# A change to a kernel

A Trainium2 kernel in raw Bass. Each change is traced through the code before it is run; then its result is given, and at the end why.

## The inputs

From the reference program:

~~~python
D_MODEL = 1024
BATCH = 1
SEQ = 256
DEPTH = 1
HEAD_DIM = 64
N_MOBA_HEADS = 6
N_DIL_HEADS = 6
N_MEM_HEADS = 4
N_MEM = 256
MOBA_BLOCK = 256
MOBA_TOPK = 3
MOBA_QCHUNK = 128
DIL_PATTERNS = ((128, 1), (512, 4), (2048, 16))
DIL_BLOCK = 128
D_FF = 2816
CONV_WIDTH = 3
ROPE_THETA = 10000.0
EPS = 1e-6
N_BRANCHES = 3
MOBA_W = N_MOBA_HEADS * HEAD_DIM
DIL_W = N_DIL_HEADS * HEAD_DIM
MEM_W = N_MEM_HEADS * HEAD_DIM
IN_COLS = 3 * MOBA_W + 3 * DIL_W + MEM_W + N_BRANCHES * D_MODEL
DEPTH_2 = 2
CHUNK = 64
Q_BLOCK = 128
LN_EPS = 1e-5
DEEPNORM_ALPHA = (2 * DEPTH_2) ** 0.25
DEEPNORM_BETA = (8 * DEPTH_2) ** -0.25
FFN_RES = 0.5
H_A = 8
HD_A = 64
ROT_A = HD_A // 4
ROPE_THETA_2 = 500000.0
A_W = H_A * 2 * HD_A
H_B = 16
P_B = 64
D_INNER = H_B * P_B
G_B = 2
N_B = 128
CONV_B = 4
CONV_DIM = D_INNER + 2 * G_B * N_B
H_C = 16
HD_C = 64
C_W = H_C * HD_C
N_BRANCH = 3
BR_W = 1024
_SEGMENTS = (A_W, A_W, A_W, D_INNER, CONV_DIM, H_B, C_W, C_W, C_W, N_BRANCH * D_MODEL)
def setup_inputs(seed=0):
    out = dict(first_inputs(seed))
    for name, value in second_inputs(seed + 1).items():
        if name != "x":
            out[name + "_2"] = value
    return out
def setup_inputs(seed=0):
    import zlib
    import numpy as np
    out = dict(_drawn_inputs(seed))
    spreads = {}
    factors = {'mix_norm_g': 8.0,
     'mem_norm_g': 8.0,
     'moba_q_norm_g': 8.0,
     'moba_k_norm_g': 8.0,
     'dil_q_norm_g': 8.0,
     'dil_k_norm_g': 8.0,
     'mem_q_norm_g': 8.0,
     'mem_k_norm_g': 8.0,
     'ffn_norm_g': 3.871,
     'ffn_conv_b': 7.688,
     'gate_bias_2': 8.0,
     'diff_lambda_2': 6.242,
     'diff_subln_g_2': 33.284,
     'ssm_conv_b_2': 8.0,
     'ssm_A_log_2': 27.856,
     'ssm_D_2': 29.426,
     'ssm_norm_g_2': 26.473}
    for name, (base, spread) in spreads.items():
        noise = np.random.default_rng([zlib.crc32(name.encode()), seed]).standard_normal(out[name].shape)
        drawn = base * np.exp(spread * noise) if base else spread * noise
        out[name] = jnp.asarray(drawn.astype(out[name].dtype))
    for name, factor in factors.items():
        out[name] = (out[name] * factor).astype(out[name].dtype)
    return out
~~~

## The kernel

This version passes the check below. Parts that the changes do not touch are left out, as marked.

~~~python
from contextlib import ExitStack
import numpy as np
import concourse.bass as bass
from concourse import mybir
ALU = mybir.AluOpType
ACT = mybir.ActivationFunctionType
F32 = mybir.dt.float32
F32R = mybir.dt.float32r
I32 = mybir.dt.int32
AX_X = mybir.AxisListType.X
P = 128
D = 1024
TOK = 256
T = TOK // P
KD = D // P
FF = 2816
KF = FF // P
FFC = KF // 2
HD = 64
BANK = 512
# ... lines 21 to 28 stand in the diff
LN_EPS = 1e-5
SCALE = HD ** -0.5
# ... lines 31 to 39 left out
PAIRS = 8
BRANCH_TILES = (3, 3, 2)
MIX = dict(qa=0, ka=1024, va=2048, zb=3072, xbc=4096, dt=5632, qc=5648, kc=6672, vc=7696, gate=8720)
NH = 16
DH = 8
# ... lines 45 to 61 left out
def constants():
# ... lines 63 to 84 left out
    half = 8
# ... lines 86 to 98 left out
    def __init__(self, name, index, mode, srcs, act, pair, evacs=1):
        self.name, self.index, self.mode, self.srcs, self.act = name, index, mode, srcs, act
        self.pair, self.evacs = pair, evacs
# ... lines 102 to 107 left out
        c.slot0 = self.slot
# ... lines 109 to 121 left out
    return [[(s, i - lag) for s, lag in zip(stages, lags) if 0 <= i - lag < n]
            for i in range(n + max(lags))]
# ... lines 124 to 132 stand in the diff
                while done < len(beats) and done < rate * halves:
                    steps += beats[done]
                    done += 1
        prev = c
    return steps + [("drain", prev)], beats[done:]
def plan_block1(plan):
# ... lines 139 to 143 left out
    beats = [[("pair1", p), ("pair1", p + 1)] for p in range(0, PAIRS, 2)]
    beats += beats_of(2 * PAIRS, ("out1", "turn1", "score1"), (3, 2, 0))
    return head, beats
def plan_layer(plan):
    def a(name, n, pair, evacs=1, w="w_mix_in_2", act="xT"):
        return Chunk(name, n, "A", [(w, h, MIX.get(name, 0) + n * BANK) for h in range(2)], act, pair, evacs)
    def b(name, n, pair, w="w_mix_in_2", act="xT"):
# ... lines 151 to 154 left out
    ffn1 = plan.ffn({"index": 0})
    ffn1["after"] = list(plan.free)
    mix = [plan.chunk(j[0](j[1], j[2], i % 2, *j[3:])) for i, j in enumerate(jobs)]
# ... lines 158 to 164 left out
    ffn2 = plan.ffn({"index": 1})
    return ffn1, mix, out, ffn2
def with_splits(steps, end):
    all_ = []
    for step in steps:
        all_.append(step)
# ... lines 171 to 181 stand in the diff
    beats += [[("snorm", 0), ("snorm", 1)]]
    tail = beats_of(NH, ("osplit", "kout", "ksum", "ksoft", "kscore"), (4, 3, 2, 1, 0))
    tail[1].append(("bsplit", 0))
    tail[1].append(("bsplit", 1))
# ... lines 186 to 192 stand in the diff
    branch = [c for c in mix if c.name == "branch"]
    before(("dout", 2 * DH - 1), ("drain", z[0]))
    before(("drain", z[0]), ("sout", 1))
# ... lines 196 to 202 stand in the diff
    head1, beats1 = plan_block1(plan)
    branch1_slot0 = plan.slot
    plan.slot += 4
    out1 = [plan.chunk(Chunk("out1", n, "A", [("w_out", h, n * BANK) for h in range(2)], "mT", n)) for n in range(2)]
    ffn0 = plan.ffn({"index": None})
    start = (plan.slot, list(plan.free))
    ffn1, mix, out2, ffn2 = plan_layer(plan)
    SLOT_LAP = plan.slot - start[0]
# ... lines 211 to 217 left out
    with ctx:
        def sb(name, shape, dt=F32):
            return ctx.enter_context(nc.sbuf_tensor(name, shape, dt))
        def sem(name):
            return ctx.enter_context(nc.semaphore(name))
# ... lines 223 to 226 left out
        ring, ring_lo = both("ring", [P, SLOTS, SLOT])
        ring_hi = sb("ring_hi", [P, HIGHS, SLOT], F32R)
# ... lines 229 to 249 left out
        oA, xs = qa, ka
# ... lines 251 to 254 left out
        memT = wide[:, 16:24, :]
# ... lines 256 to 266 left out
        small = sb("small", [P, 256])
        cols = sb("cols", [P, 256])
        rows = sb("rows", [P, 2, P])
        bcast = sb("bcast", [P, 4 * HD + 3 * NH])
# ... lines 271 to 274 left out
        act_j = sb("act_j", [P, P])
        pos = sb("pos", [P, T], I32)
        ps = ctx.enter_context(nc.psum_tensor("ps", [P, 8, BANK], F32))
        S0, S1, TB, OB = 4, 5, 6, 7
# ... lines 279 to 281 left out
        ident, ones, after, from_on = (cst(n) for n in ("ident", "ones", "after", "from_on"))
# ... lines 283 to 285 left out
        multiplied, in_loaded, par1_loaded, par_loaded, rows1_loaded = (sem(n) for n in ("multiplied", "in_loaded", "par1_loaded", "par_loaded", "rows1_loaded"))
# ... lines 287 to 292 left out
        prob1_turned, prob1_copied, out1_ready, out1_copied, branch1_free = (sem(n) for n in ("prob1_turned", "prob1_copied", "out1_ready", "out1_copied", "branch1_free"))
        mixed1, q_turned, q_copied, k_turned, k_copied = (sem(n) for n in ("mixed1", "q_turned", "q_copied", "k_turned", "k_copied"))
        d_score, d_masked, d_peak, d_exp, d_w = (sem(n) for n in ("d_score", "d_masked", "d_peak", "d_exp", "d_w"))
        d_turned, d_copied, d_out, d_sq, d_norm = (sem(n) for n in ("d_turned", "d_copied", "d_out", "d_sq", "d_norm"))
        oa_turned, oa_copied, lam_arg, lam_exp, lam_ready = (sem(n) for n in ("oa_turned", "oa_copied", "lam_arg", "lam_exp", "lam_ready"))
        dt_ready, dt_arg, dt_log, dt_done, z_exp = (sem(n) for n in ("dt_ready", "dt_arg", "dt_log", "dt_done", "z_exp"))
        xbc_begun, xbc_exp, xbc_done, xs_turned, xs_copied = (sem(n) for n in ("xbc_begun", "xbc_exp", "xbc_done", "xs_turned", "xs_copied"))
        cb_ready, cb_masked, seg_built, seg_ready, seg_exp = (sem(n) for n in ("cb_ready", "cb_masked", "seg_built", "seg_ready", "seg_exp"))
        l_ready, y_ready, y_gated, y_sq, y_sum = (sem(n) for n in ("l_ready", "y_ready", "y_gated", "y_sq", "y_sum"))
# ... lines 302 to 312 stand in the diff
            return lap(L, k + 1, 6)
        CHAIN_LAP = 2000
        class Chain:
            def __init__(self, eng, s):
                self.eng, self.sem, self.n, self.L = eng, s, 0, None
            def link(self, ins):
                self.n += 1
                ins.then_inc(self.sem, 1)
# ... lines 321 to 328 left out
        def _(sp):
# ... lines 330 to 342 left out
            def load(L, s, src):
                w, half, c0 = src
# ... lines 345 to 395 left out
            with sp.Fori(0, LAYERS) as L:
# ... lines 397 to 402 left out
                at = ROWS2["gate_b"]
                sp.dma_start(rows[at:at + 24, 0, :], ins["gate_bias_2"][bass.ds(L, 1)].rearrange("l r (a b) -> (l r a) b", b=P)).then_inc(rows_loaded, 16)
                at = ROWS2["norm"]
                sp.dma_start(rows[at:at + 8, 0, :], row("ssm_norm_g_2")).then_inc(rows_loaded, 16)
                at = ROWS2["subln"]
# ... lines 408 to 429 left out
        def tiles(b):
            return ps[:, b, :].rearrange("p (f n) -> p f n", n=TOK)
        def wait_drained(eng, L, c):
            for b, n in c.need.items():
# ... lines 434 to 446 stand in the diff
                pe.matmul(out_, stat[0], mov[0], start=first, stop=False)
                pe.matmul(out_, stat[0], mov[1], start=False, stop=False)
                return pe.matmul(out_, stat[1], mov[0], start=False, stop=last)
# ... lines 450 to 476 stand in the diff
                    for j in js:
                        for side in range(2):
                            b = 2 * j + side
                            s = s0 + b
# ... lines 481 to 493 stand in the diff
                if before_down:
                    before_down()
                for b in range(4):
                    pe.wait_ge(drained[b], lap(L, f["free0"][b] + FFC // 2 + (b < 2), FREE_LAP[b]))
# ... lines 498 to 512 stand in the diff
                    for g in range(2):
                        for k in range(4):
# ... lines 515 to 539 left out
            def score1(u):
                p, qt, nk = u // 2, u % 2, keys1(u)
# ... lines 542 to 544 left out
                for m in range(2):
                    r = slice(HD * m, HD * (m + 1))
                    mm = pe.matmul(ps[:, S0 + m, (u % 2) * TOK:(u % 2) * TOK + nk], qT[r, p, qt * P:(qt + 1) * P],
# ... lines 548 to 561 left out
            def out1_of(u):
# ... lines 563 to 569 left out
                for m in range(2):
                    for k in range(nt):
                        v = V_COL[p] + HD * m
                        mm = pe.matmul(ps[HD * m:HD * (m + 1), OB, (u % 4) * P:(u % 4 + 1) * P], tok1[:, k, v:v + HD],
                                       wt[:, u % 2, (m * nt + k) * P:(m * nt + k + 1) * P],
                                       start=(k == 0), stop=(k == nt - 1))
# ... lines 576 to 584 stand in the diff
                    score1(step[1])
                elif step[0] == "turn1":
# ... lines 587 to 590 left out
            for c in head1[-2:]:
                wait_drained(pe, None, c)
            for j in range(4):
# ... lines 594 to 613 stand in the diff
            with pe.Fori(0, LAYERS) as L:
# ... lines 615 to 619 left out
                def dt():
                    pe.wait_ge(par_loaded, lap(L, 5 * 16, 5 * 16))
                    for t in range(T):
                        for k in range(KD):
                            for part in acts["xT"]:
                                mm = pe.matmul(ps[:, OB, t * NH:(t + 1) * NH], part[:, k, t * P:(t + 1) * P].bitcast(F32), dtw[:, k, :],
                                               start=(k == 0 and part is xT_hi), stop=(k == KD - 1 and part is xT_lo))
                    mm.then_inc(dt_ready, 1)
                def turn_qk(j):
# ... lines 629 to 640 left out
                def dscore(u):
                    h, qt = u // 2, u % 2
# ... lines 643 to 647 left out
                    for m in range(2):
                        r = slice(HD * m, HD * (m + 1))
                        mm = pe.matmul(ps[:, S0 + m, (u % 2) * TOK:(u % 2) * TOK + nk], qT[r, h, qt * P:(qt + 1) * P],
                                       kT[r, h, 0:nk], start=True, stop=True)
                    mm.then_inc(d_score, 1)
                def dturn(u):
# ... lines 654 to 662 left out
                def dout(u):
                    h, nt = u // 2, 1 + u % 2
                    pe.wait_ge(d_copied, lap(L, u + 1, 2 * DH))
                    if u == 0:
                        for n in (4, 5):
# ... lines 668 to 681 stand in the diff
                        for t in range(T):
                            tr = pe.transpose(ps[:, TB + j % 2, (2 * h + t) * P:(2 * h + t + 1) * P],
                                              oA[:, t, (2 * j + h) * P:(2 * j + h + 1) * P], ident)
# ... lines 685 to 703 left out
                def cb(g):
# ... lines 705 to 708 left out
                def sdecay(u):
# ... lines 710 to 770 left out
                attention = dict(turn_qk=turn_qk, dscore=dscore, dturn=dturn, dout=dout, turn_oa=turn_oa, turn_xs=turn_xs,
                                 cb=cb, sdecay=sdecay, sout=sout, snorm=snorm, kscore=kscore, ksum=ksum, kout=kout)
# ... lines 773 to 775 left out
                wait_xT(L, 5)
# ... lines 777 to 794 stand in the diff
        @block.scalar
        def _(act):
            chain = Chain(act, act_chain)
            def norm_cols(L, event, g, b, dst, hi):
                for t in range(T):
                    act.wait_ge(hat_turned, lap(L, 4 * event + 2 * t + 1, 12))
                    for k in range(4):
# ... lines 802 to 804 left out
                        elif b is None:
                            ins_ = act.activation(o, i, ACT.Copy, scale=g[:, k:k + 1])
                        else:
                            ins_ = act.activation(o, i, ACT.Identity, scale=g[:, k:k + 1], bias=b[:, k:k + 1])
# ... lines 809 to 819 stand in the diff
            def sigmoid(places, done):
# ... lines 821 to 825 left out
            def squares(src, event):
                for t in range(T):
# ... lines 828 to 831 left out
                    act.activation(wide[:, 4:8, :].rearrange("p a n -> p (a n)"), src[:, t, :], ACT.Square,
                                   accum_out=small[:, 64 + 2 * event + t:65 + 2 * event + t]).then_inc(sq_ready, 1)
# ... lines 834 to 844 stand in the diff
                down_splits(L, f)
            def ffn_conv(f):
                def up(it, js):
                    for j in js:
                        for side in range(2):
                            split(None, f["slot0"] + 2 * j + side + HIGHS, it)
                        act.wait_ge(multiplied, f["slot0"] + 2 * j + 2 + it * 4)
# ... lines 852 to 898 left out
            def score1(u):
                nk, at = keys1(u), (u % 4) * 16
# ... lines 901 to 907 left out
            def turn1(u):
# ... lines 909 to 911 left out
                act.activation(wt[:, u % 2, 0:2 * keys1(u)], ps[:, TB, 0:2 * keys1(u)], ACT.Copy).then_inc(prob1_copied, 1)
            def out1_of(u):
                act.wait_ge(out1_ready, u + 1)
                for place in (o1T, acts["o1T"][0]):
                    ins_ = act.activation(place[:, u // 2, (u % 2) * P:(u % 2 + 1) * P], ps[:, OB, (u % 4) * P:(u % 4 + 1) * P], ACT.Copy)
                ins_.then_inc(out1_copied, 1)
            for step in steps1:
# ... lines 919 to 925 stand in the diff
                    score1(step[1])
                elif step[0] == "turn1":
# ... lines 928 to 930 left out
            for j in range(4):
                split(None, branch1_slot0 + j + HIGHS)
                act.wait_ge(mixed1, j + 1)
                act.activation(xT_hi[:, 2 * j:2 * j + 2, :], mT[:, 2 * j:2 * j + 2, :], ACT.Copy).then_inc(m_hi, 1)
# ... lines 935 to 941 left out
            with act.Fori(0, LAYERS) as L:
# ... lines 943 to 1026 left out
                def turn_qk(j):
# ... lines 1028 to 1032 left out
                def dscore(u):
                    nk, at = P * (1 + u % 2), (u % 4) * 16
# ... lines 1035 to 1041 left out
                def dturn(u):
                    nk = P * (1 + u % 2)
                    act.wait_ge(d_turned, lap(L, u + 1, 2 * DH))
                    if u >= 2:
# ... lines 1046 to 1057 stand in the diff
                        act.wait_ge(lam_ready, lap(L, 1, 1))
                    for place in (qT, kT_r):
                        ins_ = act.activation(place[:, 2 * j:2 * j + 2, :], tiles(TB + j % 2), ACT.Copy, scale=small[:, 166:167])
                    ins_.then_inc(oa_copied, 1)
                def turn_xs(j):
                    act.wait_ge(xs_turned, lap(L, j + 1, 4))
                    act.activation(xs[:, :, 2 * j * P:(2 * j + 2) * P], tiles(TB + j % 2), ACT.Copy).then_inc(xs_copied, 1)
                def sdecay(u):
# ... lines 1066 to 1106 left out
                attention = dict(turn_qk=turn_qk, dscore=dscore, dturn=dturn, dout=dout, turn_oa=turn_oa, turn_xs=turn_xs,
                                 sdecay=sdecay, snorm=snorm, bsplit=bsplit, kscore=kscore, ksum=ksum, kout=kout, drain=drain)
# ... lines 1109 to 1114 left out
                split(L, mix[0].slot0 + 1)
                for step in mixed:
# ... lines 1117 to 1123 stand in the diff
                    split(L, slot)
                act.preload_act_table(ACT.Silu)
# ... lines 1126 to 1131 left out
        def _(dve):
# ... lines 1133 to 1135 left out
            def ask_root(L, ins_):
                ins_.then_inc(root_asked, 1)
                roots[0] += 1
# ... lines 1139 to 1147 stand in the diff
            def hidden_parts(L, f, it, j):
                k = bass.ds(it * 4 + 2 * j, 2)
                dve.tensor_copy(h2_hi[:, k, :], h2[:, k, :]).then_inc(h_hi, 1)
                dve.wait_ge(h_hi, lap(L, f["h0"] + j + 1, 2 * FFC) + it * 2)
                low(h2_lo[:, k, :], h2[:, k, :], h2_hi[:, k, :]).then_inc(h_lo, 1)
# ... lines 1153 to 1178 left out
                    dve.tensor_scalar(xhat[:, t, :], src[:, t, :], r, float(D) ** 0.5, ALU.mult, ALU.mult).then_inc(hat_ready, 1)
            def ffn_mul(L, f):
# ... lines 1181 to 1192 stand in the diff
                    up(it, range(2))
                up(FFC // 2, range(1))
                down_splits(L, f)
            def ffn_conv(f):
                def up(it, js):
                    for j in js:
# ... lines 1199 to 1201 left out
                        for tap in (1, 0):
# ... lines 1203 to 1205 left out
                            for side, dst in enumerate((act_s, conv_s)):
                                for ft in range(2):
                                    tile = it * 4 + (2 * j + ft + side * KF)
                                    o = dst[:, j, ft * TOK + s:(ft + 1) * TOK]
                                    ins_ = dve.scalar_tensor_tensor(
# ... lines 1211 to 1312 left out
            def peak(L, u, nk, per, masked, peak_):
                at = (u % 4) * 16
# ... lines 1315 to 1318 left out
            def score1(u):
                p, qt, nk = u // 2, u % 2, keys1(u)
# ... lines 1321 to 1331 left out
            def turn1(u):
                nk, at = keys1(u), (u % 4) * 16
# ... lines 1334 to 1336 left out
                for m in range(2):
                    e = ex[:, u % 2, m * nk:(m + 1) * nk]
                    ins_ = dve.tensor_scalar(e, e, small[:, at + 4 + m:at + 5 + m], None, ALU.mult)
                ins_.then_inc(prob1, 1)
            for step in steps1:
# ... lines 1342 to 1348 stand in the diff
                    turn1(step[1])
            for p in range(0, PAIRS, 2):
                dve.wait_ge(out1_copied, 2 * p + 4)
                low(acts["o1T"][1][:, p:p + 2, :], o1T[:, p:p + 2, :], acts["o1T"][0][:, p:p + 2, :]).then_inc(o1_split, 1)
            dve.wait_ge(gate_ready, 12)
            for j in range(4):
                b = 4 * (j % 2)
                dve.wait_ge(multiplied, branch1_slot0 + j + 1)
# ... lines 1357 to 1359 left out
                for r in range(3):
                    e = wide[:, 8 * r + 2 * j:8 * r + 2 * j + 2, :].rearrange("p a n -> p (a n)")
                    ins_ = dve.tensor_tensor(parts[r], bank(b + r), e, ALU.mult)
# ... lines 1363 to 1396 left out
            with dve.Fori(0, LAYERS) as L:
# ... lines 1398 to 1424 left out
                def drain(c):
# ... lines 1426 to 1446 left out
                    elif c.name == "xbc":
                        for j in range(2):
                            dve.wait_ge(xbc_begun, lap(L, 2 * c.index + j + 1, 6))
                            for s in (1, 2, 3):
                                for f in range(2):
                                    k = P + (3 - s) * N_XBC + 4 * c.index + 2 * j + f
                                    o = conv_s[:, j, f * TOK + s:(f + 1) * TOK]
                                    ins_ = dve.scalar_tensor_tensor(o, tiles(2 * p + j)[:, f, 0:TOK - s], cols[:, k:k + 1], o, ALU.mult, ALU.add)
# ... lines 1455 to 1471 left out
                    elif c.name == "branch":
# ... lines 1473 to 1475 left out
                        for j in range(2):
# ... lines 1477 to 1481 left out
                            if c.r:
                                dve.wait_ge(drained[b], lap(L, c.need[b] + 1, FREE_LAP[b]))
                                ins_ = dve.tensor_tensor(m, m, conv_s[:, j, :], ALU.add)
# ... lines 1485 to 1494 left out
                def dt():
# ... lines 1496 to 1500 left out
                    dve.tensor_reduce(small[:, 160:162], pr, AX_X, ALU.add).then_inc(lam_arg, 1)
# ... lines 1502 to 1504 left out
                    link(dve.tensor_tensor(small[:, 164:165], small[:, 163:164], small[:, 162:163], ALU.subtract))
                    link(dve.tensor_scalar(small[:, 166:167], cols[:, ROWS2["subln"]:ROWS2["subln"] + 1], small[:, 169:170], None, ALU.mult))
# ... lines 1507 to 1513 stand in the diff
                    link(dve.tensor_tensor(two(0), ps[:, OB, 0:T * NH].rearrange("p (t h) -> p t h", t=T), over_t(bcast[:, 256:272]), ALU.add))
                    sync()
# ... lines 1516 to 1520 left out
                def turn_qk(j):
# ... lines 1522 to 1524 left out
                def dscore(u):
                    qt = u % 2
# ... lines 1527 to 1535 left out
                def dturn(u):
                    nk, at = P * (1 + u % 2), (u % 4) * 16
                    dve.wait_ge(d_exp, lap(L, u + 1, 2 * DH))
# ... lines 1539 to 1541 left out
                    link(dve.reciprocal(small[:, at + 4:at + 6], small[:, at + 2:at + 4]))
                    sync()
                    link(dve.tensor_scalar(e0, e0, small[:, at + 4:at + 5], None, ALU.mult))
# ... lines 1545 to 1556 stand in the diff
                    low(qT_r[:, k, :], qT[:, k, :], kT_r[:, k, :]).then_inc(oa_split, 1)
                def bsplit(g):
                    k = slice(4 * g, 4 * g + 4)
                    dve.wait_ge(ob_hi, lap(L, g + 1, 2))
                    low(zT_lo[:, k, :], zT[:, k, :], xbc_r[:, k, :]).then_inc(ob_split, 1)
# ... lines 1562 to 1566 left out
                def cb(g):
                    dve.wait_ge(cb_ready, lap(L, g + 1, 2))
                    dve.tensor_tensor(cbm[:, g, :], ps[:, S0 + g, 0:CAUS], cst("causal"), ALU.mult).then_inc(cb_masked, 1)
                def sdecay(u):
# ... lines 1571 to 1576 left out
                    for t, r in enumerate((slice(0, TOK), slice(TOK, CAUS))):
                        ins_ = dve.scalar_tensor_tensor(lmat[:, u % 2, r], ex[:, u % 2, r], dts[:, 2, t * NH + u:t * NH + u + 1],
                                                        cbm[:, g, r], ALU.mult, ALU.mult)
                    ins_.then_inc(l_ready, 1)
                def sout(u):
# ... lines 1582 to 1588 stand in the diff
                        dve.tensor_tensor(zT[:, p, :], s, zT[:, p, :], ALU.mult).then_inc(y_gated, 1)
                def snorm(g):
                    dve.wait_ge(y_root, lap(L, g + 1, 2))
                    r = sm[:, g, 0:TOK]
                    for k in range(4 * g, 4 * g + 4):
                        w = cols[:, ROWS2["norm"] + k:ROWS2["norm"] + k + 1]
                        ins_ = dve.scalar_tensor_tensor(zT[:, k, :], zT[:, k, :], w, r, ALU.mult, ALU.mult)
                    ins_.then_inc(o_b, 1)
                def kscore(u):
# ... lines 1598 to 1604 left out
                    dve.scalar_tensor_tensor(z, ps[:, S0 + u % 2, 0:CAUS], SCALE, cst("strict_neg"), ALU.mult, ALU.add).then_inc(s_masked, 1)
                    dve.wait_ge(s_masked, lap(L, u + 1, NH))
                    dve.scalar_tensor_tensor(lmat[:, u % 2, :], z, -1.0, z, ALU.mult, ALU.max).then_inc(s_abs, 1)
                def ksoft(u):
                    dve.wait_ge(s_log, lap(L, u + 1, NH))
                    b = lmat[:, u % 2, :]
                    dve.scalar_tensor_tensor(b, sm[:, u % 2, 0:CAUS], 0.0, b, ALU.max, ALU.add).then_inc(s_soft, 1)
                def ksum(u):
# ... lines 1613 to 1619 stand in the diff
                ffn_mul(L, ffn1)
                turn_rows()
                layer_norm(0, ffn1["slot0"] + 3 * FFC, FFN_RES / ALPHA, ffn1["after"])
                split(L, mix[0].slot0 + 1)
                for step in mixed:
# ... lines 1625 to 1631 stand in the diff
                    split(L, slot)
                layer_norm(1, out2[1].slot0 + 2, 1 / ALPHA, out2[1].after)
                split(L, ffn2["slot0"] + 1)
# ... lines 1635 to 1638 left out
        def _(pool):
# ... lines 1640 to 1654 left out
            def root(L, a):
                roots[0] += 1
                pool.wait_ge(root_asked, lap(L, roots[0], ROOTS_LAP))
                n = a.shape[-1]
                pool.tensor_tensor(a, a, cst("minus_half").to_broadcast([P, n]), ALU.pow).then_inc(root_done, 1)
# ... lines 1660 to 1669 left out
            with pool.Fori(0, LAYERS) as L:
# ... lines 1671 to 1680 left out
                def sdecay(u):
# ... lines 1682 to 1686 left out
                    for n, (m, t) in enumerate(((after, 0), (after, 1), (ones, 1))):
                        ins_ = pool.tensor_tensor(seg_w[:, u % 2, n * P:(n + 1) * P], m,
                                                  dts[:, 4, t * NH + u:t * NH + u + 1].to_broadcast([P, P]), ALU.mult)
                    ins_.then_inc(seg_built, 1)
                residual(0)
# ... lines 1692 to 1700 stand in the diff
            pool.wait_ge(x_ready, x_count(LAYERS, 0))
# ... lines 1702 to 1724 left out
~~~

## The check

Each version is built for the chip and then run in the instruction-level simulator with its race detector on. The run must end, and the outputs must be finite and agree with the reference within bounds. A version can fail by a data race, a semaphore race, a deadlock, NaN or inf, wrong values, a read of memory that it has not written, or a refusal by the build. The simulator fills memory that was never written with NaN and refuses most reads of bytes that still belong to an earlier tile. The race detector takes semaphore waits and drains, with what follows from them, as order. Queue order serves between TensorE's matmuls and transposes, except in the row-tile case below; on another engine it does not order a compute instruction's write after an earlier compute instruction's read, whatever the distance. It also counts as data races, when nothing orders them, two engines on one PSUM bank and 32-partition quadrant, reads included; two matmuls from different row tiles of one tiling mode into one bank and quadrant; and two Pool instructions in which different Q7 cores both read or both write the same 16 partitions, the cores being counted from each operand's start partition. A wait on an engine's compute instruction covers its earlier compute instructions. Most reads of SBUF or PSUM bytes last written under another tensor's name are refused, padding included.

## Change 1, to the kernel above

~~~diff
--- before.py
+++ after.py
@@ -21,8 +21,9 @@
 LAYERS = 2
 SLOTS = 4
 HIGHS = 2
+HALVES = 2
 SLOT = 2048
-RATE1, RATE2 = 2.0, 1.75
+RATE1, RATE2 = 1.0, 0.875
 ALPHA = (2 * LAYERS) ** 0.25
 FFN_RES = 0.5
 RMS_EPS = 1e-6
@@ -124,9 +125,9 @@
 def woven(chunks, beats, first, rate):
     steps, done, halves, prev = [], 0, 0, None
     for n, c in enumerate(chunks):
-        for half in range(2):
-            steps.append(("half", c, half))
-            if half == 0 and prev is not None:
+        for part in range(2 * HALVES):
+            steps.append(("half", c, part // HALVES, part % HALVES))
+            if part == 0 and prev is not None:
                 steps.append(("drain", prev))
             if n >= first:
                 halves += 1
@@ -171,11 +172,12 @@
         if step[0] == "half":
             s = step[1].slot0 + step[2] + HIGHS
             if s < end:
-                all_.append(("split", s))
+                all_.append(("split", s, step[3]))
     return all_
 def mixer_steps(mix):
     beats = [[("turn_qk", 2 * j), ("turn_qk", 2 * j + 1)] for j in range(4)]
     beats += beats_of(2 * DH, ("dout", "dturn", "dscore"), (3, 2, 0))
+    beats += [[("dnorm", 0)]]
     beats += [[("turn_oa", 0), ("turn_oa", 1)], [("turn_oa", 2), ("turn_oa", 3)]]
     beats += [[("turn_xs", 0), ("turn_xs", 1)], [("turn_xs", 2), ("turn_xs", 3)], [("cb", 0), ("cb", 1)]]
     beats += beats_of(NH, ("sout", "sdecay"), (2, 0))
@@ -186,7 +188,7 @@
     beats += tail
     steps, rest = woven(mix, beats, 6, RATE2)
     assert not rest
-    steps.insert(steps.index(("half", mix[6], 0)), ("dt",))
+    steps.insert(steps.index(("half", mix[6], 0, 0)), ("dt",))
     def before(a, b):
         assert steps.index(a) < steps.index(b), (a, b)
     z = [c for c in mix if c.name == "zb"]
@@ -196,7 +198,7 @@
     before(("drain", z[1]), ("sout", NH // 2 + 1))
     before(("sout", NH - 1), ("drain", branch[0]))
     for b, last in ((0, ("turn_oa", 3)), (2, ("bsplit", 1)), (4, ("osplit", NH - 1))):
-        before(last, ("half", branch[b], 0))
+        before(last, ("half", branch[b], 0, 0))
     return steps
 def program(nc, ins, out):
     plan = Plan()
@@ -302,11 +304,11 @@
         o_b, s_score, s_masked, s_abs, s_log = (sem(n) for n in ("o_b", "s_score", "s_masked", "s_abs", "s_log"))
         s_soft, s_sum, s_arg, s_exp, s_out = (sem(n) for n in ("s_soft", "s_sum", "s_arg", "s_exp", "s_out"))
         s_copied, mixed_sem, out_stored = (sem(n) for n in ("s_copied", "mixed_sem", "out_stored"))
-        w_hi, w_lo, h_hi, h_lo, gate_ready = (sem(n) for n in ("w_hi", "w_lo", "h_hi", "h_lo", "gate_ready"))
+        w_hi, w_lo, h_hi, h_lo, gate_ready, first_used = (sem(n) for n in ("w_hi", "w_lo", "h_hi", "h_lo", "gate_ready", "first_used"))
         o1_split, m_hi, m_split, y_root = (sem(n) for n in ("o1_split", "m_hi", "m_split", "y_root"))
         oa_split, ob_hi, ob_split, oc_split = (sem(n) for n in ("oa_split", "ob_hi", "ob_split", "oc_split"))
         root_asked, root_done = sem("root_asked"), sem("root_done")
-        ROOTS_LAP = 3 * T + 2 * DH
+        ROOTS_LAP = 3 * T + 1
         def lap(L, k, per):
             return k if L is None else L * per + k
         def x_count(L, k):
@@ -434,13 +436,21 @@
                 eng.wait_ge(drained[b], lap(L, n + c.evacs, FREE_LAP[b]))
         def wait_products(eng, L, c, more=0):
             eng.wait_ge(multiplied, lap(L, c.slot0 + 2, SLOT_LAP) + more)
+        by_rows = {c.slot0 + h for c in head1 + out1 + mix + out2 if c.mode == "A" for h in range(2)}
+        by_rows |= {f["slot0"] + 2 * FFC + i for f in (ffn0, ffn1, ffn2) for i in range(FFC)}
+        def half_of(place, s, q):
+            if s in by_rows:
+                return place[:, q * SLOT // HALVES:(q + 1) * SLOT // HALVES]
+            return place.rearrange("p (k n) -> p k n", n=TOK)[:, :, q * P:(q + 1) * P]
         def wait_loaded(eng, L, s, more=0):
             extra = 16 * (len(BRANCH_TILES) - 1) if s >= branch1_slot0 else 0
             eng.wait_ge(w_loaded[s % SLOTS], lap(L, 16 * (s // SLOTS + 1) + extra, 16 * SLOT_LAP // SLOTS) + more)
         @block.tensor
         def _(pe):
-            def wait_block(L, s, more=0):
-                pe.wait_ge(w_lo, lap(L, s + 1, SLOT_LAP) + more)
+            def wait_block(L, s, q, it=0):
+                pe.wait_ge(w_lo, lap(L, HALVES * s + q + 1, HALVES * SLOT_LAP) + it * (HALVES * SLOTS))
+            def used(mm, q):
+                mm.then_inc(multiplied if q else first_used, 1)
             def block(s, n):
                 return [a.rearrange("p (k n) -> p k n", n=n) for a in (ring_hi[:, s % HIGHS, :], ring_lo[:, s % SLOTS, :])]
             def product(out_, stat, mov, first, last):
@@ -450,27 +460,26 @@
             def wait_xT(L, event):
                 pe.wait_ge(xT_act, lap(L, 2 * event, 6))
                 pe.wait_ge(xT_dve, lap(L, 2 * event, 6))
-            def half(L, c, h):
+            def half(L, c, h, q):
                 act = acts[c.act]
-                if h == 0:
+                if h == 0 and q == 0:
                     for b, n in c.need.items():
                         if n:
                             pe.wait_ge(drained[b], lap(L, n, FREE_LAP[b]))
                 s = c.slot0 + h
-                wait_block(L, s)
+                wait_block(L, s, q)
                 if c.mode == "A":
                     w = block(s, BANK)
                     for t in range(T):
-                        for k in range(4):
+                        for k in (2 * q, 2 * q + 1):
                             mm = product(bank(2 * c.pair + t), [a[:, 4 * h + k, t * P:(t + 1) * P] for a in act], [v[:, k, :] for v in w],
                                          h == 0 and k == 0, h == 1 and k == 3)
                 else:
                     w = block(s, TOK)
-                    for f in range(2):
-                        for k in range(KD):
-                            mm = product(tiles(2 * c.pair + h)[:, f, :], [v[:, k, f * P:(f + 1) * P] for v in w], [a[:, k, :] for a in act],
-                                         k == 0, k == KD - 1)
-                mm.then_inc(multiplied, 1)
+                    for k in range(KD):
+                        mm = product(tiles(2 * c.pair + h)[:, q, :], [v[:, k, q * P:(q + 1) * P] for v in w], [a[:, k, :] for a in act],
+                                     k == 0, k == KD - 1)
+                used(mm, q)
             def ffn(L, f, event, before_down=None):
                 s0 = f["slot0"]
                 def up(it, js):
@@ -481,13 +490,13 @@
                             if side == 0:
                                 wait_xT(L, event)
                             pe.wait_ge(drained[b], lap(L, f["free0"][b], FREE_LAP[b]) + it)
-                            wait_block(L, s, it * SLOTS)
                             w = block(s, TOK)
-                            for ft in range(2):
+                            for q in range(HALVES):
+                                wait_block(L, s, q, it)
                                 for k in range(KD):
-                                    mm = product(tiles(b)[:, ft, :], [v[:, k, ft * P:(ft + 1) * P] for v in w],
+                                    mm = product(tiles(b)[:, q, :], [v[:, k, q * P:(q + 1) * P] for v in w],
                                                  [a[:, k, :] for a in acts["xT"]], k == 0, k == KD - 1)
-                            mm.then_inc(multiplied, 1)
+                                used(mm, q)
                 with pe.Fori(0, FFC // 2) as it:
                     up(it, range(2))
                 up(FFC // 2, range(1))
@@ -498,15 +507,15 @@
                 pe.wait_ge(h_lo, lap(L, f["h0"] + FFC, 2 * FFC))
                 for i in range(FFC):
                     s = s0 + 2 * FFC + i
-                    wait_block(L, s)
                     w = block(s, D)
-                    for t in range(T):
-                        for n in range(2):
-                            for k in range(2):
+                    for k in range(HALVES):
+                        wait_block(L, s, k)
+                        for t in range(T):
+                            for n in range(2):
                                 mm = product(bank(2 * n + t), [a[:, 2 * i + k, t * P:(t + 1) * P] for a in (h2_hi, h2_lo)],
                                              [v[:, k, n * BANK:(n + 1) * BANK] for v in w],
                                              i == 0 and k == 0, i == FFC - 1 and k == 1)
-                    mm.then_inc(multiplied, 1)
+                        used(mm, k)
             def norm(L, event, src):
                 for t in range(T):
                     pe.wait_ge(hat_ready, lap(L, 2 * event + t + 1, 6))
@@ -576,9 +585,9 @@
                 mm.then_inc(out1_ready, 1)
             for step in steps1:
                 if step[0] == "half":
-                    if step[1].act == "memT" and step[2] == 0:
+                    if step[1].act == "memT" and step[2:] == (0, 0):
                         wait_xT(None, 2)
-                    half(None, step[1], step[2])
+                    half(None, *step[1:])
                 elif step[0] == "pair1":
                     pair1(step[1])
                 elif step[0] == "score1":
@@ -594,20 +603,20 @@
                 s = branch1_slot0 + j
                 if j >= 2:
                     pe.wait_ge(branch1_free, j - 1)
-                wait_block(None, s)
                 w = block(s, TOK)
-                k0 = 0
-                for r, n in enumerate(BRANCH_TILES):
-                    for f in range(2):
+                for q in range(HALVES):
+                    wait_block(None, s, q)
+                    k0 = 0
+                    for r, n in enumerate(BRANCH_TILES):
                         for k in range(k0, k0 + n):
-                            mm = product(tiles(4 * (j % 2) + r)[:, f, :], [v[:, k, f * P:(f + 1) * P] for v in w],
+                            mm = product(tiles(4 * (j % 2) + r)[:, q, :], [v[:, k, q * P:(q + 1) * P] for v in w],
                                          [a[:, k, :] for a in acts["o1T"]], k == k0, k == k0 + n - 1)
-                    k0 += n
-                mm.then_inc(multiplied, 1)
+                        k0 += n
+                    used(mm, q)
             pe.wait_ge(m_split, 4)
             for c in out1:
-                for h in range(2):
-                    half(None, c, h)
+                for part in range(2 * HALVES):
+                    half(None, c, part // HALVES, part % HALVES)
             norm(None, 2, xhat)
             ffn(None, ffn0, 3)
             norm(None, 3, x)
@@ -668,14 +677,14 @@
                             wait_drained(pe, L, mix[n])
                         pe.wait_ge(k_copied, lap(L, 4, 4))
                     else:
-                        pe.wait_ge(d_norm, lap(L, u, 2 * DH))
+                        pe.wait_ge(d_sq, lap(L, u, 2 * DH))
                     for k in range(nt):
                         mm = pe.matmul(ps[:, OB, (u % 4) * P:(u % 4 + 1) * P], wt[:, u % 2, k * P:(k + 1) * P],
                                        va[:, k, h * P:(h + 1) * P], start=(k == 0), stop=(k == nt - 1))
                     mm.then_inc(d_out, 1)
                 def turn_oa(j):
                     if j < 2:
-                        pe.wait_ge(d_norm, lap(L, 2 * DH, 2 * DH))
+                        pe.wait_ge(d_norm, lap(L, T, T))
                     else:
                         pe.wait_ge(oa_copied, lap(L, j - 1, 4))
                     for h in range(2):
@@ -777,18 +786,18 @@
                 for step in mixed:
                     if step[0] == "half":
                         c = step[1]
-                        if c.name == "branch" and c.index == 0 and step[2] == 0:
+                        if c.name == "branch" and c.index == 0 and step[2:] == (0, 0):
                             ready, n = ((oa_split, 4), (ob_split, 2), (oc_split, NH // 2))[c.r]
                             pe.wait_ge(ready, lap(L, n, n))
-                        half(L, c, step[2])
+                        half(L, *step[1:])
                     elif step[0] == "dt":
                         dt()
                     elif step[0] in attention:
                         attention[step[0]](step[1])
                 pe.wait_ge(m_split, lap(L, 8, 4))
                 for c in out2:
-                    for h in range(2):
-                        half(L, c, h)
+                    for part in range(2 * HALVES):
+                        half(L, c, part // HALVES, part % HALVES)
                 norm(L, 5, xhat)
                 ffn(L, ffn2, 6)
                 norm(L, 6, xhat)
@@ -809,11 +818,16 @@
                     chain.link(ins_)
                     chain.sync()
                     act.activation(hi[:, 0:4, t * P:(t + 1) * P], dst[:, 0:4, t * P:(t + 1) * P], ACT.Copy).then_inc(xT_act, 1)
+            def split_half(L, s, q, it=0):
+                if q == 0:
+                    wait_loaded(act, L, s, it * 16)
+                if L is not None or s >= HIGHS:
+                    whole = q or (s in by_rows) != (s - HIGHS in by_rows)
+                    act.wait_ge(multiplied if whole else first_used, lap(L, s - HIGHS + 1, SLOT_LAP) + it * SLOTS)
+                act.activation(half_of(ring_hi[:, s % HIGHS, :], s, q), half_of(ring[:, s % SLOTS, :], s, q), ACT.Copy).then_inc(w_hi, 1)
             def split(L, s, it=0):
-                wait_loaded(act, L, s, it * 16)
-                if L is not None or s >= HIGHS:
-                    act.wait_ge(multiplied, lap(L, s - HIGHS + 1, SLOT_LAP) + it * SLOTS)
-                act.activation(ring_hi[:, s % HIGHS, :], ring[:, s % SLOTS, :], ACT.Copy).then_inc(w_hi, 1)
+                for q in range(HALVES):
+                    split_half(L, s, q, it)
             def down_splits(L, f):
                 for s in range(f["slot0"] + 2 * FFC + HIGHS, f["slot0"] + 3 * FFC + f["ahead"]):
                     split(L, s)
@@ -834,11 +848,11 @@
             def ffn_silu(L, f):
                 def up(it, js):
                     for j in js:
+                        split(L, f["slot0"] + 2 * j + HIGHS, it)
                         act.wait_ge(multiplied, lap(L, f["slot0"] + 2 * j + 1, SLOT_LAP) + it * 4)
                         act.wait_ge(drained[2 * j + 1], lap(L, f["free0"][2 * j + 1], FREE_LAP[2 * j + 1]) + it)
                         act.activation(act_s[:, j, :], bank(2 * j), ACT.Silu).then_inc(drained[2 * j], 1)
-                        for side in range(2):
-                            split(L, f["slot0"] + 2 * j + side + HIGHS, it)
+                        split(L, f["slot0"] + 2 * j + 1 + HIGHS, it)
                 with act.Fori(0, FFC // 2) as it:
                     up(it, range(2))
                 up(FFC // 2, range(1))
@@ -919,7 +933,7 @@
                 if step[0] == "drain":
                     (drain_tok if step[1].name == "tok" else drain_gate1)(step[1])
                 elif step[0] == "split":
-                    split(None, step[1])
+                    split_half(None, *step[1:])
                 elif step[0] == "pair1":
                     pair1(step[1])
                 elif step[0] == "score1":
@@ -1046,12 +1060,13 @@
                         act.wait_ge(d_out, lap(L, u - 1, 2 * DH))
                     act.activation(wt[:, u % 2, 0:nk], ps[:, TB, (u % 2) * TOK:(u % 2) * TOK + nk], ACT.Copy).then_inc(d_copied, 1)
                 def dout(u):
-                    at = (u % 4) * 16
                     act.wait_ge(d_out, lap(L, u + 1, 2 * DH))
                     if u:
                         act.wait_ge(d_sq, lap(L, u, 2 * DH))
-                    act.activation(act_j[:, :], ps[:, OB, (u % 4) * P:(u % 4 + 1) * P], ACT.Square,
-                                   accum_out=small[:, at + 7:at + 8]).then_inc(d_sq, 1)
+                    o = ps[:, OB, (u % 4) * P:(u % 4 + 1) * P]
+                    act.activation(oA[:, u % 2, (u // 2) * P:(u // 2 + 1) * P], o, ACT.Copy)
+                    n = 184 + (u % 2) * DH + u // 2
+                    act.activation(act_j[:, :], o, ACT.Square, accum_out=small[:, n:n + 1]).then_inc(d_sq, 1)
                 def turn_oa(j):
                     act.wait_ge(oa_turned, lap(L, j + 1, 4))
                     if j == 0:
@@ -1117,7 +1132,7 @@
                     if step[0] == "dt":
                         dt()
                     elif step[0] == "split":
-                        split(L, step[1])
+                        split_half(L, *step[1:])
                     elif step[0] in attention:
                         attention[step[0]](step[1])
                 for slot in range(out2[0].slot0 + HIGHS, ffn2["slot0"] + 1):
@@ -1139,9 +1154,13 @@
                 dve.wait_ge(root_done, lap(L, roots[0], ROOTS_LAP))
             def low(lo, whole, hi):
                 return dve.tensor_tensor(lo, whole, hi.bitcast(F32), ALU.subtract)
+            def split_half(L, s, q, it=0):
+                dve.wait_ge(w_hi, lap(L, HALVES * s + q + 1, HALVES * SLOT_LAP) + it * (HALVES * SLOTS))
+                low(half_of(ring_lo[:, s % SLOTS, :], s, q), half_of(ring[:, s % SLOTS, :], s, q), half_of(ring_hi[:, s % HIGHS, :], s, q))\
+                    .then_inc(w_lo, 1)
             def split(L, s, it=0):
-                dve.wait_ge(w_hi, lap(L, s + 1, SLOT_LAP) + it * SLOTS)
-                low(ring_lo[:, s % SLOTS, :], ring[:, s % SLOTS, :], ring_hi[:, s % HIGHS, :]).then_inc(w_lo, 1)
+                for q in range(HALVES):
+                    split_half(L, s, q, it)
             def down_splits(L, f):
                 for s in range(f["slot0"] + 2 * FFC + HIGHS, f["slot0"] + 3 * FFC + f["ahead"]):
                     split(L, s)
@@ -1181,12 +1200,13 @@
                 def up(it, js):
                     for j in js:
                         b = 2 * j
+                        split(L, f["slot0"] + b + HIGHS, it)
+                        split_half(L, f["slot0"] + b + 1 + HIGHS, 0, it)
                         dve.wait_ge(drained[b], lap(L, f["free0"][b] + 1, FREE_LAP[b]) + it)
                         dve.wait_ge(multiplied, lap(L, f["slot0"] + b + 2, SLOT_LAP) + it * 4)
                         dve.tensor_tensor(h2[:, bass.ds(it * 4 + 2 * j, 2), :].rearrange("p a n -> p (a n)"),
                                           act_s[:, j, :], bank(b + 1), ALU.mult).then_inc(drained[b + 1], 1)
-                        split(L, f["slot0"] + b + HIGHS, it)
-                        split(L, f["slot0"] + b + 1 + HIGHS, it)
+                        split_half(L, f["slot0"] + b + 1 + HIGHS, 1, it)
                         dve.wait_ge(drained[b + 1], lap(L, f["free0"][b + 1] + 1, FREE_LAP[b + 1]) + it)
                         hidden_parts(L, f, it, j)
                 with dve.Fori(0, FFC // 2) as it:
@@ -1342,7 +1362,7 @@
                 if step[0] == "drain":
                     drain1(step[1])
                 elif step[0] == "split":
-                    split(None, step[1])
+                    split_half(None, *step[1:])
                 elif step[0] == "score1":
                     score1(step[1])
                 elif step[0] == "turn1":
@@ -1507,7 +1527,7 @@
                     sync()
                     dve.tensor_tensor(small[:, 165:166], small[:, 164:165], small[:, 168:169], ALU.subtract).then_inc(lam_ready, 1)
                     for m in range(2):
-                        link(dve.tensor_copy(small[HD * m:HD * (m + 1), 176:184], bcast[HD * m:HD * (m + 1), 288 + m:304:2]))
+                        link(dve.tensor_copy(small[HD * m:HD * (m + 1), 168 + 32:176 + 32], bcast[HD * m:HD * (m + 1), 288 + m:304:2]))
                     dve.wait_ge(dt_ready, lap(L, 1, 1))
                     two = lambda n: dts[:, n, :].rearrange("p (t h) -> p t h", t=T)
                     over_t = lambda a: a.unsqueeze(1).to_broadcast([P, T, NH])
@@ -1545,12 +1565,13 @@
                     link(dve.tensor_tensor(small[:, at + 6:at + 7], small[:, at + 5:at + 6], small[:, 165:166], ALU.mult))
                     sync()
                     dve.scalar_tensor_tensor(e0, e1, small[:, at + 6:at + 7], e0, ALU.mult, ALU.add).then_inc(d_w, 1)
-                def dout(u):
-                    h, qt, at = u // 2, u % 2, (u % 4) * 16
-                    dve.wait_ge(d_sq, lap(L, u + 1, 2 * DH))
-                    ask_root(L, dve.tensor_scalar(small[:, at + 8:at + 9], small[:, at + 7:at + 8], 1.0 / P, LN_EPS, ALU.mult, ALU.add))
-                    dve.tensor_scalar(oA[:, qt, h * P:(h + 1) * P], ps[:, OB, (u % 4) * P:(u % 4 + 1) * P],
-                                      small[:, at + 8:at + 9], None, ALU.mult).then_inc(d_norm, 1)
+                def dnorm(_):
+                    r = small[:, 184:184 + 2 * DH]
+                    dve.wait_ge(d_sq, lap(L, 2 * DH, 2 * DH))
+                    ask_root(L, dve.tensor_scalar(r, r, 1.0 / P, LN_EPS, ALU.mult, ALU.add))
+                    for t in range(T):
+                        o = oA[:, t, :].rearrange("p (h d) -> p h d", d=P)
+                        dve.tensor_tensor(o, o, r[:, t * DH:(t + 1) * DH].unsqueeze(2).to_broadcast([P, DH, P]), ALU.mult).then_inc(d_norm, 1)
                 def turn_oa(j):
                     dve.wait_ge(oa_copied, lap(L, j + 1, 4))
                     k = slice(2 * j, 2 * j + 2)
@@ -1582,7 +1603,7 @@
                     if u % 2:
                         p = u // 2
                         dve.wait_ge(y_ready, lap(L, u + 1, NH))
-                        d = small[:, 176 + p:177 + p]
+                        d = small[:, 200 + p:201 + p]
                         s = sm[:, p % 2, 0:TOK]
                         link(dve.scalar_tensor_tensor(s, xbc[:, p, :], d, ps[:, TB + p % 2, 0:TOK], ALU.mult, ALU.add))
                         sync()
@@ -1613,7 +1634,7 @@
                     z = sm[:, u % 2, 0:CAUS]
                     dve.wait_ge(s_sum, lap(L, u + 1, NH))
                     dve.tensor_tensor(z, z, ps[:, TB, 0:CAUS], ALU.subtract).then_inc(s_arg, 1)
-                attention = dict(turn_qk=turn_qk, dscore=dscore, dturn=dturn, dout=dout, cb=cb, sdecay=sdecay, sout=sout,
+                attention = dict(turn_qk=turn_qk, dscore=dscore, dturn=dturn, dnorm=dnorm, cb=cb, sdecay=sdecay, sout=sout,
                                  turn_oa=turn_oa, bsplit=bsplit, osplit=osplit, snorm=snorm, kscore=kscore, ksoft=ksoft, ksum=ksum, drain=drain)
                 for slot in range(HIGHS):
                     split(L, ffn1["slot0"] + slot)
@@ -1625,7 +1646,7 @@
                     if step[0] == "dt":
                         dt()
                     elif step[0] == "split":
-                        split(L, step[1])
+                        split_half(L, *step[1:])
                     elif step[0] in attention:
                         attention[step[0]](step[1])
                 for slot in range(out2[0].slot0 + HIGHS, ffn2["slot0"] + 1):
@@ -1692,9 +1713,8 @@
                 for step in mixed:
                     if step[0] == "sdecay":
                         sdecay(step[1])
-                    elif step[0] == "dout":
-                        at = (step[1] % 4) * 16
-                        root(L, small[:, at + 8:at + 9])
+                    elif step[0] == "dnorm":
+                        root(L, small[:, 184:184 + 2 * DH])
                 residual(1)
                 residual(2)
                 chain.leave()
~~~

### Trace

1. Hunks in order.
- Constants: `HALVES = 2`; the rates are halved.
- `woven`, `with_splits`: four parts per chunk; splits carry a half index.
- `mixer_steps`: a `dnorm` beat after the dout beats.
- Semaphores: `first_used` is added; `ROOTS_LAP = 3 * T + 1`.
- `by_rows`, `half_of`: which half of a 2048-element slot is touched.
- PE `half`, `ffn`, branch1: per-half waits on `w_lo` and increments through `used`.
- PE `dout`, `turn_oa`: waits move to `d_sq` and to a two-count `d_norm`.
- ACT and DVE `split_half`: `ring_hi` and `ring_lo` per half; ffn splits are reordered.
- ACT `dout` copies PSUM into `oA`, with sums in `small` 184..199; DVE `dnorm` scales `oA`; the `D` columns move to 200..207; Pool takes one [P,16] root.

2. Do the halves agree between splitter and matmul? Mode A reads `for k in (2 * q, 2 * q + 1)` of 512-wide blocks, so q=0 is elements 0..1023, which is the rows form. Mode B reads `v[:, k, q * P:(q + 1) * P]` with n=256, which is the columns form. Down products read `v[:, k, ...]` of 1024, the rows form, and those slots are in `by_rows`. Branch1 uses columns and is not in the set. These agree.

3. Counts. Each slot adds one to `first_used` (q=0) and one to `multiplied` (q=1), so slot s gives s+1 on both. `w_hi` and `w_lo` reach 2s+q+1. Slot 0: 1, 2. In the ffn loop `it` adds 4 slots, hence `it * (HALVES * SLOTS)` = 8 halves and `it * SLOTS` on the used counts. The lap is doubled the same way. The mixed order is (h0,q0), (h0,q1), (h1,q0), (h1,q1), so increments stay in slot order.

4. The ffn tail: `up(FFC // 2, range(1))` has it=5, j=0, so it splits static slots slot0+2 and slot0+3, really slot0+22 and slot0+23, the first two down slots. `half_of` sees the static s and cuts columns, while PE reads rows after only `wait_block(L, s, 0)`. Is half 1 of slot 22 possibly unsplit? Before the down loop PE executes `pe.wait_ge(h_lo, lap(L, f["h0"] + FFC, 2 * FFC))`. In `ffn_mul` the last `hidden_parts` follows `split_half(..., 1, it)` on DVE, and a wait on a compute instruction covers its engine's earlier compute instructions. Both slots are therefore finished. In `ffn_conv` the DVE split lines are left out.

5. Overwriting at that point. Real slot 22 overwrites slot 20, both by columns: q=0 waits `first_used`, whose matmuls read columns 0..127 of each 256, the bytes written. Slot 24 over 22: PE reads 22 by rows and 24 is cut by rows, so q=0 after `first_used` touches only elements 0..1023. DVE's earlier reads of `ring_hi` are covered through `h_lo`, PE and `first_used`. Where the modes differ, `whole` selects `multiplied`. At the head of a lap ffn1's up slots follow a down slot in both laps, so the static test is right both times.

6. `ring` and `ring_lo` come from one `both("ring", ...)`. DVE writes a half in place after `w_hi` for that half, which ACT read in the same shape, as both use the same static s. Refills rest on whole-slot progress in lines not printed, and `multiplied` still means the whole slot.

7. Can the reordered ffn lock? ACT: split of slot 2j+2 needs slot 2j; Silu needs slot 2j and the earlier multiply; split of 2j+3 needs slot 2j+1. DVE: two halves of 2j+2, half 0 of 2j+3, then the multiply, which needs Silu (earlier on ACT) and slot 2j+1. PE's slot 2j+1 needs only splits of the previous pair and the previous trip's drain. No cycle, at it=0, 3 or 5.

8. Can a mode change lock the weave? With `whole`, ACT's split (s,0) waits for PE's second half, and a beat may stand between. DVE then waits on `w_hi`. A PE step in that beat that needs a DVE or ACT step of the same beat (for example `dturn`, after DVE's `d_w`) would close a cycle. This needs an A/B change while such a beat runs. The first six mixer chunks precede any beats, so a change from chunk 5 to 6 has none between. The later order of `jobs`, and where `vc` falls, are left out. In the sout phase PE's `sout(u)` would take `l_ready` from a `sdecay` two beats earlier, which does not close the cycle. The printed lines do not decide this; it stays the main risk.

9. PE accumulation. Mode B finishes group q=0 before `k == 0` starts q=1 in the same bank; the Trainium skill's PSUM page says `first_mm` clears bits and not data, so the finished half survives. Branch1 finishes all three q=0 groups first, in different banks. Down starts each of four banks at i=0, k=0 once.

10. `dout`. PE writes bank OB for u after `d_sq` ≥ u. ACT's Copy precedes its Square, which increments `d_sq`, so both reads of the bank are covered. DVE no longer reads OB there, so no second engine meets it. `act_j` is guarded by `d_sq` ≥ u. `oA` is `qa`, the same tensor name, and its transposes precede PE's `dout(0)`, on which ACT waits.

11. `dnorm`. Index 184 + (u%2)*8 + u//2: u=0 gives 184, u=7 gives 195, u=15 gives 199. DVE waits 16 on `d_sq`, so every column and every `oA` block is written. It scales by 1/128, adds the epsilon and asks Pool; `root_done` returns before the multiply. `r[:, t * DH:(t + 1) * DH]` broadcast to [P, 8, 128] matches heads per token tile. Two increments meet `lap(L, T, T)`. Roots per lap: 6 + 1 = 7 = `3 * T + 1`.

12. Lost waits. DVE `dout` used to hold `drain` of z0 behind attention. `dout(15)` is beat 22, emitted at part 26 (chunk 12); `dnorm` is beat 23, at part 27. The `before` assert puts z0's drain after `dout(15)`, and drains come at a chunk's first part, so part 29 at the earliest, behind `dnorm`'s wait.

13. Columns: `small` is 256 wide. `D` is written at 200:208 and read at `200 + p`, p in 0..7; disjoint from 184..199 and from the printed 160..169. Uses in unprinted lines cannot be checked.

14. Weighing. No printed line closes a fault. The riskiest new access is PE reading slots 22 and 23 by rows after a column split, closed by the `h_lo` wait. The remaining danger is a deadlock at a mode change inside the weave, which depends on unprinted order. The forecast is a pass, with deadlock as the likeliest failure.

Verdict before the run: it passes the check (chance of passing: 64 in 100).

### Result

The version passed the check.

## Why change 1 passed

A near version failed with a data race:

~~~text
RaceCondition: Single-core race (core 0)
WRITE(ring_hi) without proper synchronization with prior op READ(ring_hi) which is DVE instruction #169, but this WRITE is only synchronized with DVE instructions through #152.
Prior Instruction I-11255 : DVE TensorTensor wait:S[w_hi]>=22 out=[dt.float32r@ring_r_set+5120:[[8192, 128], [1, 1024]]] in=[dt.float32@ring_set+5120:[[8192, 128], [1, 1024]], dt.float32@ring_hi_set+1024:[[4096, 128], [1, 1024]]] op=AluOpType.subtract  update:S[w_lo]++1
[cut]
~~~

From that version to this one:

~~~diff
--- before.py
+++ after.py
@@ -823,5 +823,6 @@
                     wait_loaded(act, L, s, it * 16)
                 if L is not None or s >= HIGHS:
-                    act.wait_ge(multiplied if q else first_used, lap(L, s - HIGHS + 1, SLOT_LAP) + it * SLOTS)
+                    whole = q or (s in by_rows) != (s - HIGHS in by_rows)
+                    act.wait_ge(multiplied if whole else first_used, lap(L, s - HIGHS + 1, SLOT_LAP) + it * SLOTS)
                 act.activation(half_of(ring_hi[:, s % HIGHS, :], s, q), half_of(ring[:, s % SLOTS, :], s, q), ACT.Copy).then_inc(w_hi, 1)
             def split(L, s, it=0):
~~~

The easiest place to break is a `ring_hi` slot passing from a rows block to a columns block. `half_of` cuts rows blocks into contiguous 1024-element halves and the others into 128 columns of every 256, so a first half by columns also covers bytes of a second half by rows.

The near version waited only on `first_used` for q=0. Its message shows that: the read has `S[w_hi]>=22`, and 2s+q+1 = 22 gives slot 10, q=1. `ring_set+5120` is 2·2048+1024 (10 % 4 = 2), and `ring_hi_set+1024` with `[1, 1024]` is a rows second half. The unnamed write is likely slot 12, q=0, cut by columns. `first_used` at 11 implies only slot 10's first DVE subtraction, so the second, #169, is unordered.

Here `whole = q or (s in by_rows) != (s - HIGHS in by_rows)` makes that write wait for `multiplied` at 11. PE's second-half products of slot 10 come after `wait_block(L, s, q)`, that is `w_lo` at 22, which #169 itself raises. With equal cuts the halves are disjoint and `first_used` suffices. The deciding rule, that semaphore waits and what follows from them count as order, is the check's; the overlap is the code's.

On a chip. No chip run of this version is shown, and a pass in the simulator leaves that open.

The trace in hindsight. The forecast was right. Step 5 decided it: "Where the modes differ, `whole` selects `multiplied`" is exactly the line the near version lacked, though the step does not spell out DVE's pending subtraction, and step 14 ranks the `h_lo` case as riskiest instead. 

Step 8 left a deadlock open because the order of `jobs` is not printed; it looked only at the mixer, whereas the near message, with slot 10, points to the first block's weave. The pass settles the doubt for both weaves in the simulator. Steps 4, 6, 8 and 13 mark left-out lines (`ffn_conv` splits, refills, `jobs`, other uses of `small`); the run met no fault there.

To carry over. When a buffer's reuse wait is split into halves, check that successive occupants are cut the same way. Where the cuts differ, the first half must wait for every reader of those bytes of the old block that it overwrites, including the engine that derives the low part.
